# A change to a kernel

A Trainium2 kernel in raw Bass. Each change is traced through the code before it is run; then its result is given, and at the end why.

## The inputs

From the reference program:

~~~python
D_MODEL = 1024
BATCH = 1
SEQ = 512
DEPTH = 2
DEC_BATCH = 1
DEC_SEQ = 64
PAST_LEN = 1024
CHUNK = 64
N_PREV_CHUNKS = 8
N_BAND = N_PREV_CHUNKS + 1
BAND_ROWS = N_PREV_CHUNKS * CHUNK
D_MIX = D_MODEL
HEADS_A = 8
HEAD_DIM_A = 64
WIDTH_A = HEADS_A * HEAD_DIM_A
HEADS_R = 4
HEAD_DIM_R = 128
WIDTH_R = HEADS_R * HEAD_DIM_R
N_PROJ = 3 * WIDTH_A + 4 * WIDTH_R
REL_CLIP = 2 * CHUNK
D_FF = -(-8 * D_MODEL // (3 * 256)) * 256
ROPE_BASE = 10000.0
RMS_EPS = 1e-6
GN_EPS = 1e-5
NEG_INF = -1e30
kernel_name = "hybrid_band_attn_retention_stream_step"
_drawn_inputs = setup_inputs
def setup_inputs(seed: int = 0) -> dict:
    key = jax.random.key(seed)
    ks = jax.random.split(key, 16)
    a_rows = min(BAND_ROWS, PAST_LEN)
    nrm = lambda k, shape, s: jax.random.normal(k, shape, jnp.float32) * s
    return {
        "x_prompt": nrm(ks[0], (BATCH, SEQ, D_MODEL), 1.0),
        "x_sample": nrm(ks[1], (DEC_BATCH, DEC_SEQ, D_MODEL), 1.0),
        "cache_a_k": nrm(ks[2], (DEPTH, DEC_BATCH, a_rows, HEADS_A, HEAD_DIM_A), 1.0),
        "cache_a_v": nrm(ks[3], (DEPTH, DEC_BATCH, a_rows, HEADS_A, HEAD_DIM_A), 1.0),
        "state_ret": nrm(ks[4], (DEPTH, DEC_BATCH, HEADS_R, HEAD_DIM_R, HEAD_DIM_R), 0.5),
        "norm_mix": 1.0 + nrm(ks[5], (DEPTH, D_MODEL), 0.02),
        "w_in": nrm(ks[6], (DEPTH, D_MODEL, N_PROJ), D_MODEL ** -0.5),
        "q_norm": 1.0 + nrm(ks[7], (DEPTH, HEAD_DIM_A), 0.02),
        "k_norm": 1.0 + nrm(ks[8], (DEPTH, HEAD_DIM_A), 0.02),
        "rel_table": nrm(ks[9], (DEPTH, HEADS_A, 2 * REL_CLIP + 1), 0.1),
        "ret_norm": 1.0 + nrm(ks[10], (DEPTH, WIDTH_R), 0.02),
        "w_out": nrm(ks[11], (DEPTH, D_MIX, D_MODEL), D_MIX ** -0.5),
        "norm_ffn": 1.0 + nrm(ks[12], (DEPTH, D_MODEL), 0.02),
        "w_gate": nrm(ks[13], (DEPTH, D_MODEL, D_FF), D_MODEL ** -0.5),
        "w_up": nrm(ks[14], (DEPTH, D_MODEL, D_FF), D_MODEL ** -0.5),
        "w_down": nrm(ks[15], (DEPTH, D_FF, D_MODEL), D_FF ** -0.5),
    }
def setup_inputs(seed=0):
    import zlib
    import numpy as np
    out = dict(_drawn_inputs(seed))
    spreads = {}
    factors = {'q_norm': 8.0,
     'k_norm': 2.693,
     'rel_table': 4.834,
     'ret_norm': 4.476,
     'norm_ffn': 2.759,
     'cache_a_k': 8.0,
     'cache_a_v': 8.0}
    for name, (base, spread) in spreads.items():
        noise = np.random.default_rng([zlib.crc32(name.encode()), seed]).standard_normal(out[name].shape)
        drawn = base * np.exp(spread * noise) if base else spread * noise
        out[name] = __import__('jax').numpy.asarray(drawn.astype(out[name].dtype))
    for name, factor in factors.items():
        out[name] = (out[name] * factor).astype(out[name].dtype)
    return out
~~~

## The kernel

This version passes the check below. Parts that the changes do not touch are left out, as marked.

~~~python
import concourse.bass as bass
from concourse import mybir
from contextlib import ExitStack
F32 = mybir.dt.float32
F32R = mybir.dt.float32r
ALU = mybir.AluOpType
ACT = mybir.ActivationFunctionType
P = 128
DEPTH = 2
D = 1024
KD = D // P
SEQ, DEC, PAST = 512, 64, 1024
TOK = SEQ + DEC
HALF = TOK // 2
QT = SEQ // P
TT = QT + 1
HA, DA = 8, 64
HR, DR = 4, 128
WA, WR = HA * DA, HR * DR
# ... lines 20 to 24 left out
U_IN = (3 * WA + 4 * WR) // P
U_OUT = D // P
U_GROUP = 2 * FT + U_OUT
U_LAYER = U_IN + U_OUT + GROUPS * U_GROUP
RING = 2
STRIP = 5 * P
LINE = STRIP + P - 1
GAINS = 2 * KD + 2 + WR // P
EV = RING + KD
RMS_EPS, GN_EPS = 1e-6, 1e-5
MASKED = 1e30
C_ID = 0
C_COS = C_ID + P
C_SIN = C_COS + SEQ
C_QDEC = C_SIN + SEQ
C_KDEC = C_QDEC + HR * DEC
C_ROT = C_KDEC + TT * HR
C_SEL = C_ROT + 4
C_ONE = C_SEL + 2 * WA // P * 16
C_EPS = C_ONE + 1
C_ALL = C_EPS + 2
# ... lines 46 to 49 left out
def rows(t):
    return P if t < QT else DEC
# ... lines 52 to 56 left out
    return bass.AP(tensor=ap.tensor, offset=ap.offset + step * (n - 1), ap=dims)
def build(nc, x_prompt, x_sample, cache_k, cache_v, state_in, norm_mix, w_in, q_norm, k_norm, rel_table,
# ... lines 59 to 61 left out
    with ctx:
# ... lines 63 to 65 left out
        A_MIX = A_X + KD * ROW
        A_SH = A_MIX + 2 * KD * ROW
# ... lines 68 to 74 left out
        mix = place("mix", [P, KD, 2, TOK], F32R, A_MIX)
# ... lines 76 to 87 left out
        dmask = place("dmask", [P, RING, SEQ], F32, A_S2 + RING * STRIP * 4)
        s_in = place("s_in", [P, HR, DR], F32, A_S2 + RING * STRIP * 4 + RING * SEQ * 4)
        assert A_S2 + RING * STRIP * 4 + RING * SEQ * 4 + HR * DR * 4 <= A_W
        gate = qk[:, 4:8, :]
        kd_tok = place("kd_tok", [P, RING, TT, P], F32, A_SH)
        st_tmp = place("st_tmp", [P, 2, DR], F32, A_SH + 5120)
        st_swap = place("st_swap", [P, 2, DR], F32, A_SH + 6144)
        st_out = place("st_out", [P, RING, 2, DR], F32, A_SH + 7168)
# ... lines 96 to 103 left out
        def sb(name, shape, dt=F32):
            return ctx.enter_context(nc.sbuf_tensor(name, shape, dt))
        cst = sb("cst", [P, C_ALL])
# ... lines 107 to 109 left out
        work = sb("work", [P, 3, TOK])
        pt = sb("pt", [P, RING, SEQ])
        o_tok = sb("o_tok", [P, RING, TT, P])
        qd = sb("qd", [P, RING, DEC])
# ... lines 114 to 120 stand in the diff
        least = sb("least", [P, 4])
        sums = sb("sums", [P, RING, TT])
        rsum = sb("rsum", [P, RING, TT])
        bn = sb("bn", [P, TT, 6])
        mv = sb("mv", [P, TT, 2])
        gnr = sb("gnr", [P, TT])
        gni = sb("gni", [P, TT])
        ps = ctx.enter_context(nc.psum_tensor("ps", [P, 8, 512], F32))
# ... lines 129 to 131 left out
        hi_done, lo_done, w_used, evacuated = sem("hi_done"), sem("lo_done"), sem("w_used"), sem("evacuated")
        ident_in, const_in, gains_in, gains_ps, gains_set, gain_cur = (sem(n) for n in (
            "ident_in", "const_in", "gains_in", "gains_ps", "gains_set", "gain_cur"))
        rel_in, line_made, line_out = sem("rel_in"), sem("line_made"), sem("line_out")
        x_ps = sem("x_ps")
        x_in = [sem(f"x_in{s}") for s in range(2)]
        h_hi, h_lo, sq_done, sq_sum = sem("h_hi"), sem("h_lo"), sem("sq_done"), sem("sq_sum")
        half_ps, half_out = sem("half_ps"), sem("half_out")
# ... lines 140 to 144 left out
        ret_ready, tok_ps, tok_evac, g_silu = (sem(n) for n in ("ret_ready", "tok_ps", "tok_evac", "g_silu"))
# ... lines 146 to 155 left out
        dmask_loaded = [sem(f"dmask_loaded{s}") for s in range(RING)]
        state_loaded = sem("state_loaded")
        kd_ps, kd_evac, r_ps, decayed, sv_done, qd_ready = (sem(n) for n in (
            "kd_ps", "kd_evac", "r_ps", "decayed", "sv_done", "qd_ready"))
        bn_parts, bn_done, gn_root, gn_inv, gn_normed, or_ps, or_done, or_hi, or_lo = (sem(n) for n in (
            "bn_parts", "bn_done", "gn_root", "gn_inv", "gn_normed", "or_ps", "or_done", "or_hi", "or_lo"))
        st_ps, st_sum, st_swapped, st_done = (sem(n) for n in ("st_ps", "st_sum", "st_swapped", "st_done"))
        st_stored = [sem(f"st_stored{s}") for s in range(RING)]
# ... lines 164 to 167 left out
        ident = cst[:, C_ID:C_ID + P]
# ... lines 169 to 177 left out
        def wait_apart(eng, *waits):
            for semaphore, count in waits:
                eng.wait_ge(semaphore, count)
            eng.sem_inc(passed[eng.engine], 1)
        FIRST_OUT = U_IN
        FIRST_FFN = U_IN + U_OUT
        DOWN = 2 * FT
        ITEMS_A = [(h, t) for h in range(HA) for t in range(TT)]
        ITEMS_R = [(h, t) for h in range(HR) for t in range(TT)]
# ... lines 187 to 199 stand in the diff
            for s in range(2):
# ... lines 201 to 208 stand in the diff
                sp.dma_start(w_raw[:, slot, 0:k, :], src).then_inc(raw_loaded[slot], 16)
            with sp.Fori(0, DEPTH) as l:
# ... lines 211 to 219 left out
                    load_out(0, s)
                sp.wait_ge(tok_evac, 3 * TT * l + TT)
                sp.dma_start(nv_prompt[l, 0].rearrange("(t p) h d -> p t (h d)", p=P), va[:, 0:QT, :]).then_inc(va_out, 16)
                sp.dma_start(nv_sample[l, 0].rearrange("p h d -> p (h d)"), va[0:DEC, QT, :]).then_inc(va_out, 16)
                def load_mask(h):
                    if h >= RING:
                        sp.wait_ge(decayed, NR * l + TT * (h - RING + 1))
                    sp.dma_start(dmask[:, h % RING, :], decay[h]).then_inc(dmask_loaded[h % RING], 16)
                for h in range(RING):
                    load_mask(h)
                for h in range(HR):
                    sp.wait_ge(st_done, HR * l + h + 1)
                    for i, dst in enumerate((ns_prompt, ns_sample)):
                        sp.dma_start(dst[l, 0, h], st_out[:, h % RING, i, :]).then_inc(st_stored[h % RING], 16)
                    if h + RING < HR:
                        load_mask(h + RING)
                with sp.Fori(1, U_OUT // 2) as c2:
                    c = 2 * c2
                    for s in range(2):
                        load_out(c, s)
# ... lines 240 to 258 left out
        def _(pool):
# ... lines 260 to 263 left out
            with pool.Fori(0, DEPTH) as l:
# ... lines 265 to 275 left out
                def load_cached_keys(p):
                    if p:
                        wait_apart(pool, (kct_ps, HA // 2 * l + p))
                    pool.dma_start(kc_tok[:], cache_of(cache_k, p)).then_inc(kc_loaded, 16)
                def load_cached_values(p):
                    if p >= RING:
                        wait_apart(pool, (pv_done, NA * l + 2 * TT * (p - RING + 1)))
                    pool.dma_start(vc_tok[:, p % RING, :, :], cache_of(cache_v, p)).then_inc(vc_loaded[p % RING], 16)
                wait_apart(pool, (w_used, U_LAYER * l + RING))
                for h in range(RING):
                    load_strip(h)
                pool.dma_start(s_in[:], state_in[l, 0].rearrange("h d e -> d h e")).then_inc(state_loaded, 16)
                for h in range(RING):
                    mask_strip(h)
                wait_apart(pool, (qk_normed, 8 * l + 8))
# ... lines 291 to 297 left out
                for h in range(RING, HA):
                    load_strip(h)
                    mask_strip(h)
                    p = h // 2 + 1
                    if h % 2 and p < HA // 2:
                        load_cached_keys(p)
                        load_cached_values(p)
        @block.scalar
        def _(eng):
            def hi(slot, count, n, k):
                eng.wait_ge(raw_loaded[slot], count)
                eng.wait_ge(w_used, n + 1)
                nc.scalar.activation(w_hi[:, slot, 0:k, :], w_raw[:, slot, 0:k, :], ACT.Copy).then_inc(hi_done, 1)
            def norm_in(l, which, dst, k):
                eng.wait_ge(evacuated, x_count(l, which) + k + 1)
# ... lines 313 to 326 left out
            for l in range(DEPTH):
                r = GAINS * l
                eng.dma_start(gain_rows[r:r + KD, :], norm_mix[l].rearrange("(k p) -> k p", p=P)).then_inc(gains_in, 16)
                eng.dma_start(gain_rows[r + KD:r + 2 * KD, :], norm_ffn[l].rearrange("(k p) -> k p", p=P)).then_inc(gains_in, 16)
                for i, src in enumerate((q_norm, k_norm)):
                    for half in range(2):
# ... lines 333 to 338 stand in the diff
                    hi(n % 2, 16 * (U_LAYER // 2) * l + 16 * (n // 2 + 1), U_LAYER * l + n, k)
                unit_hi(0)
                eng.wait_ge(gain_cur, l + 1)
# ... lines 342 to 348 left out
                for n in range(8):
                    if n >= 2:
                        unit_hi(n + 1)
                    eng.wait_ge(evacuated, U_LAYER * l + n + EV + 1)
# ... lines 353 to 358 stand in the diff
                nc.scalar.activation(qk_root_col[:, SEQ:TOK], ps[0:16, 7, 0:DEC], ACT.Sqrt, scale=1.0 / DA,
                                     bias=cst[0:16, C_EPS:C_EPS + 1]).then_inc(qk_root, 1)
                unit_hi(12)
                def half_unit(i):
                    if i % 2 == 0:
                        unit_hi(FIRST_HALF + i // 2 + 1)
# ... lines 365 to 371 left out
                def cache_keys(p):
                    eng.wait_ge(kct_ps, HA // 2 * l + p + 1)
                    nc.scalar.activation(kc_t[:], ps[:, 3, :], ACT.Copy).then_inc(kct_evac, 1)
                def attn_out(p):
                    eng.wait_ge(ot_ps, HA // 2 * l + p + 1)
                    nc.scalar.activation(q_rev[:, p, 0:SEQ].rearrange("p (t q) -> p t q", t=QT),
# ... lines 378 to 385 stand in the diff
                        cache_keys(k // 10)
# ... lines 387 to 393 left out
                    nc.scalar.activation(work[0:r, k % 3, 0:w], work[0:r, k % 3, 0:w], ACT.Exp, scale=-1.0,
                                         bias=least[0:r, k % 4:k % 4 + 1],
                                         accum_out=sums[0:r, h % 2, t:t + 1]).then_inc(exped, 1)
                eng.wait_ge(ka_out, 32 * l + 32)
                for t in range(TT):
                    tok_copy(l, 2, vr, t)
                def attn_hi(p):
# ... lines 401 to 434 stand in the diff
                    def group_hi(i, s, k=KD):
                        hi(s, 8 * U_LAYER * l + 8 * i + (8 * (FIRST_FFN + U_GROUP * g - s) + 16),
                           U_LAYER * l + i + (FIRST_FFN + U_GROUP * g), k)
                    def silu(f):
                        eng.wait_ge(evacuated, U_LAYER * l + 2 * f + (FIRST_FFN + U_GROUP * g + EV + 1))
# ... lines 440 to 444 left out
                    def gate_up(f, early=False):
# ... lines 446 to 448 left out
                        if not early:
                            group_hi(2 * f + 2, 0)
# ... lines 451 to 457 stand in the diff
                    with eng.Fori(1, FT - 1) as f:
# ... lines 459 to 475 left out
        def _(dve):
# ... lines 477 to 498 left out
            def rms_rows(l, which):
                dve.wait_ge(rms_bcast, 2 * l + which + 1)
                nc.vector.tensor_copy(row_f[:, 0:SEQ], ps[:, 7, :])
                nc.vector.tensor_copy(row_f[:, SEQ:TOK], ps[:, 6, P:P + DEC]).then_inc(rms_row, 1)
# ... lines 503 to 518 stand in the diff
            nc.vector.tensor_scalar(line[:, 0:far], line[:, 2 * TOK + 2 * REL:2 * TOK + 2 * REL + 1].to_broadcast([DEPTH * HA, far]),
# ... lines 520 to 532 stand in the diff
                    norm_lo(l, 0, mix, k)
# ... lines 534 to 540 left out
                    scaled(U_LAYER * l + n, n % 2, qk[:, n, :])
# ... lines 542 to 547 stand in the diff
                last.then_inc(rope_rows, 1)
# ... lines 549 to 555 left out
                unit_lo(12)
# ... lines 557 to 566 stand in the diff
                    if n < FIRST_HALF + 8:
                        if i >= 2:
                            dve.wait_ge(ret_ready, 16 * l + i - 1)
                        dst, H = qk_ret[:, n - FIRST_HALF, c], P // 2
# ... lines 571 to 577 stand in the diff
                        if i == 16 + half:
                            dve.wait_ge(ret_ready, 16 * l + 16)
                        dst = vt[:, j, c] if j < 4 else gate[:, j - 4, c]
                        nc.vector.tensor_tensor(dst, bank, row_f[:, c], ALU.mult).then_inc(out, 1)
# ... lines 582 to 631 left out
                def head_normalise(h):
                    dve.wait_ge(exped, NA * l + TT * (h + 1))
                    nc.vector.reciprocal(rsum[:, h % 2, 0:QT], sums[:, h % 2, 0:QT])
                    nc.vector.reciprocal(rsum[0:DEC, h % 2, QT:TT], sums[0:DEC, h % 2, QT:TT]).then_inc(sums_inv, 1)
                    dve.wait_ge(sums_inv, HA * l + h + 1)
                    dve.wait_ge(pv_done, NA * l + TT * (h + 1))
                    p, c = h // 2, DA * (h % 2)
                    if p >= RING:
                        dve.wait_ge(ot_ps, HA // 2 * l + p - 1)
                    nc.vector.tensor_tensor(o_tok[:, p % 2, 0:QT, c:c + DA],
                                            ps[:, 6 + h % 2, 0:QT * DA].rearrange("p (t d) -> p t d", t=QT),
                                            rsum[:, h % 2, 0:QT].unsqueeze(2).to_broadcast([P, QT, DA]), ALU.mult)
                    nc.vector.tensor_scalar(o_tok[0:DEC, p % 2, QT, c:c + DA], ps[0:DEC, 6 + h % 2, QT * DA:TT * DA],
                                            rsum[0:DEC, h % 2, QT:TT], None, ALU.mult).then_inc(o_normed, 1)
                def attn_lo(p):
# ... lines 647 to 658 stand in the diff
                    h, t = ITEMS_R[k]
                    r, w = rows(t), P * (t + 1) if t < QT else DEC
                    c = SEQ - w if t < QT else SEQ - P
                    dve.wait_ge(r_ps, NR * l + k + 1)
# ... lines 663 to 666 left out
                    nc.vector.tensor_tensor(work[0:r, k % 3, 0:w], ps[0:r, 2 + k % 2, 0:w], dmask[0:r, h % RING, c:c + w],
                                            ALU.mult).then_inc(decayed, 1)
                def query_decay(h):
                    dve.wait_ge(ret_ready, 16 * l + 16)
                    if h >= RING:
                        dve.wait_ge(sv_done, NR * l + TT * (h - RING + 1))
# ... lines 673 to 679 stand in the diff
                        last = nc.vector.bn_stats(bn[0:rows(t), t, :], ret_tile(h, t))
# ... lines 681 to 685 left out
                def group_normalise(h):
# ... lines 687 to 692 left out
                    for t in range(TT):
                        last = nc.vector.tensor_scalar(o_tok[0:rows(t), h % 2, t, :], ret_tile(h, t), mv[0:rows(t), t, 0:1],
                                                       gni[0:rows(t), t:t + 1], ALU.subtract, ALU.mult)
# ... lines 696 to 702 stand in the diff
                                                   ALU.mult, ALU.mult).then_inc(or_done, 1)
                def gated_lo(h):
                    dve.wait_ge(or_hi, HR * l + h + 1)
                    nc.vector.tensor_tensor(mix[:, 4 + h, 1, :], gate[:, h, :], mix[:, 4 + h, 0, :].bitcast(F32), ALU.subtract).then_inc(or_lo, 1)
                def states(h):
                    H = P // 2
                    dve.wait_ge(st_ps, HR * l + h + 1)
                    nc.vector.tensor_copy(st_tmp[:, 0, :], ps[:, 1, P:2 * P])
                    nc.vector.scalar_tensor_tensor(st_tmp[:, 1, :], s_in[:, h, :], float(gamma(h) ** DEC), ps[:, 1, 2 * P:3 * P],
                                                   ALU.mult, ALU.add).then_inc(st_sum, 1)
                    dve.wait_ge(st_sum, HR * l + h + 1)
                    if h >= RING:
                        dve.wait_ge(st_stored[h % RING], 32 * (HR // RING) * l + 32 * (h // RING))
                    for i in range(2):
                        c = C_ROT + 2 * i + 1
                        nc.vector.tensor_scalar(st_swap[0:H, i, :], st_tmp[H:P, i, :], cst[H:P, c:c + 1], None, ALU.mult)
                        last = nc.vector.tensor_scalar(st_swap[H:P, i, :], st_tmp[0:H, i, :], cst[0:H, c:c + 1], None, ALU.mult)
                    last.then_inc(st_swapped, 1)
                    dve.wait_ge(st_swapped, HR * l + h + 1)
                    for i in range(2):
                        c = C_ROT + 2 * i
                        last = nc.vector.scalar_tensor_tensor(st_out[:, h % RING, i, :], st_tmp[:, i, :], cst[:, c:c + 1],
                                                              st_swap[:, i, :], ALU.mult, ALU.add)
# ... lines 726 to 764 stand in the diff
                        lo(s, U_LAYER * l + i + first, k)
# ... lines 766 to 812 left out
        def _(pe):
            PASSES = ((w_hi, 0), (w_hi, 1), (w_lo, 0))
            def unit(n, slot, nk, src, ready=None, bank=None, midway=None):
                pe.wait_ge(lo_done, n + RING + 1)
                if bank is None:
                    pe.wait_ge(evacuated, n + EV - 1)
                    bank = 2 * slot
                for k in range(nk):
                    if ready:
                        ready(k)
                    if midway and k == nk // 2:
                        midway()
                    for i, (w, part) in enumerate(PASSES):
                        for half in range(2):
                            last = nc.tensor.matmul(ps[:, bank + half, 0:HALF], w[:, slot, k, :],
                                                    src[:, k, part, HALF * half:HALF * half + HALF],
# ... lines 829 to 834 stand in the diff
                                            start=True, stop=True)
# ... lines 836 to 850 left out
            pe.sem_inc(w_used, RING)
# ... lines 852 to 859 stand in the diff
                    r = rows(t)
# ... lines 861 to 871 stand in the diff
                def mix_ready(k):
                    pe.wait_ge(h_lo, 2 * KD * l + k + 1)
# ... lines 874 to 891 left out
                def half_unit(i):
                    n, half = FIRST_HALF + i // 2, i % 2
                    if half == 0:
                        pe.wait_ge(lo_done, U_LAYER * l + n + RING + 1)
# ... lines 896 to 907 stand in the diff
                def spread_roots(i):
# ... lines 909 to 997 left out
                def pair_out(p):
                    pe.wait_ge(o_normed, HA * l + 2 * p + 2)
                    pe.wait_ge(biased, NA * l + min(2 * TT * (p + 1) + QT, NA))
                    for t in range(TT):
                        r = rows(t)
                        dst = ps[:, 2, tok(t)] if t < QT else ps[:, 3, 0:DEC]
                        last = nc.tensor.transpose(dst, o_tok[0:r, p % 2, t, :], ident[0:r, 0:r])
# ... lines 1005 to 1012 stand in the diff
                        scores(k)
                    if 0 <= k - 2 < NA:
                        probs(k - 2)
                    if 0 <= k - 3 < NA:
# ... lines 1017 to 1030 stand in the diff
                    last.then_inc(kd_ps, 1)
                def ret_scores(k):
# ... lines 1033 to 1043 left out
                def ret_values(k):
# ... lines 1045 to 1049 left out
                    if t < QT:
                        for s in range(t + 1):
                            last = nc.tensor.matmul(ps[:, 4 + h % 2, P * t:P * t + P], work[:, k % 3, P * s:P * s + P], v[:, s, :],
# ... lines 1053 to 1064 stand in the diff
                    nc.tensor.matmul(ps[:, 1, 2 * P:3 * P], kd_tok[0:DEC, h % 2, QT, :], v[0:DEC, QT, :],
# ... lines 1066 to 1072 stand in the diff
                        last = nc.tensor.transpose(dst, o_tok[0:r, h % 2, t, :], ident[0:r, 0:r])
                    last.then_inc(or_ps, 1)
                pe.wait_ge(ot_out, HA // 2 * l + HA // 2)
# ... lines 1076 to 1100 stand in the diff
                    for s in range(2):
                        unit(U_LAYER * l + c + (FIRST_OUT + s), s, KD, mix)
                def ffn_ready(k):
                    pe.wait_ge(h_lo, 2 * KD * l + KD + k + 1)
# ... lines 1105 to 1136 left out
    half = DR // 2
# ... lines 1138 to 1145 left out
    scale = DR ** -0.5
    decay = np.zeros((HR, P, SEQ))
# ... lines 1148 to 1173 left out
    const, spread, decay = tables()
# ... lines 1175 to 1184 left out
~~~

## The check

Each version is built for the chip and then run in the instruction-level simulator with its race detector on. The run must end, and the outputs must be finite and agree with the reference within bounds. A version can fail by a data race, a semaphore race, a deadlock, NaN or inf, wrong values, a read of memory that it has not written, or a refusal by the build. The simulator fills memory that was never written with NaN and refuses most reads of bytes that still belong to an earlier tile.

## Change 1, to the kernel above

~~~diff
--- before.py
+++ after.py
@@ -114,7 +114,7 @@
         spread = sb("spread", [16, KD * P])
         qk_root_col, qk_col = work[0:16, 1, :], work[0:16, 2, :]
         gain_rows = pt[0:DEPTH * GAINS, 0, 0:P]
-        gains = sb("gains", [P, DEPTH, GAINS])
+        gains = sb("gains", [P, DEPTH + 1, GAINS])
         gain = sb("gain", [P, GAINS])
         root = sb("root", [P, TT])
         inv = sb("inv", [P, TT])
@@ -187,13 +187,16 @@
         NA, NR = len(ITEMS_A), len(ITEMS_R)
         STEPS_A = NA + 4
         FIRST_HALF = 3 * WA // P
-        HALVES = 2 * (U_IN - FIRST_HALF)
+        UNITS_H = U_IN - FIRST_HALF
         PRE = 6
+        STEPS_R = NR + TT
+        AT_A = [k for k in range(NA) if k % 10 in (0, 3, 4, 7)] + [NA, NA + 2]
+        AT_R = [k for k in range(NR - 2) if k % TT in (0, TT - 1) and k > 1 and k < NR - TT + 1] + [NR + 2, NR + 3]
+        FIRST_R = PRE + len(AT_A)
+        assert FIRST_R + len(AT_R) == 2 * UNITS_H and FIRST_R == 2 * (UNITS_H - HR)
         NORM_ORDER = [j + 4 * i for j in range(4) for i in range(2)]
-        def halves_before(k):
-            if k > NA:
-                return min(HALVES, HALVES - 2 + (k - NA))
-            return PRE + (HALVES - 2 - PRE) * k // NA
+        def half_bank(i):
+            return i % 2 if i < FIRST_R else 6 + i % 2
         @block.sync
         def _(sp):
             sp.dma_start(cst[:, C_ID:C_ID + P], const[:, C_ID:C_ID + P]).then_inc(ident_in, 16)
@@ -201,8 +204,6 @@
                 c = slice(D // 2 * s, D // 2 * s + D // 2)
                 sp.dma_start(stage[:, 0:QT, c], x_prompt[0].rearrange("(t p) d -> p t d", p=P)[:, :, c]).then_inc(x_in[s], 16)
                 sp.dma_start(stage[0:DEC, QT, c], x_sample[0][:, c]).then_inc(x_in[s], 16)
-            sp.dma_start(cst[:, P:C_ALL], const[:, P:C_ALL]).then_inc(const_in, 16)
-            sp.dma_start(spread[:], spread_in).then_inc(const_in, 16)
             def load(slot, n, src, k):
                 sp.wait_ge(hi_done, n + 1)
                 sp.wait_ge(lo_done, n + 1)
@@ -333,6 +334,8 @@
                         eng.dma_start(gain_rows[r + 2 * KD + i:r + 2 * KD + i + 1, DA * half:DA * half + DA],
                                        src[l:l + 1, :]).then_inc(gains_in, 16)
                 eng.dma_start(gain_rows[r + 2 * KD + 2:r + GAINS, :], ret_norm[l].rearrange("(k p) -> k p", p=P)).then_inc(gains_in, 16)
+            eng.dma_start(cst[:, P:C_ALL], const[:, P:C_ALL]).then_inc(const_in, 16)
+            eng.dma_start(spread[:], spread_in).then_inc(const_in, 16)
             eng.sem_inc(hi_done, RING)
             with eng.Fori(0, DEPTH) as l:
                 def unit_hi(n, k=KD):
@@ -353,6 +356,7 @@
                     nc.scalar.activation(mix_sq[:, n, :], qk[:, n, :], ACT.Square).then_inc(sq_done, 1)
                 for n in range(9, 12):
                     unit_hi(n)
+                eng.wait_ge(line_out, 16)
                 eng.wait_ge(qk_stat, l + 1)
                 nc.scalar.activation(qk_root_col[:, 0:SEQ], ps[0:16, 6, :], ACT.Sqrt, scale=1.0 / DA,
                                      bias=cst[0:16, C_EPS:C_EPS + 1])
@@ -378,8 +382,8 @@
                                          backwards(ps[:, 2, :].rearrange("p (t q) -> p t q", t=QT), P), ACT.Copy)
                     nc.scalar.activation(q_rev[:, p, SEQ:TOK], backwards(ps[:, 3, 0:DEC], DEC), ACT.Copy).then_inc(ot_out, 1)
                 for k in range(STEPS_A + 1):
-                    for i in range(halves_before(k), halves_before(k + 1)):
-                        half_unit(i)
+                    if k in AT_A:
+                        half_unit(PRE + AT_A.index(k))
                     if k >= 14 and (k - 14) % 10 == 0:
                         attn_out((k - 14) // 10)
                     if k % 10 == 0 and k < NA:
@@ -401,34 +405,46 @@
                     eng.wait_ge(w_used, U_LAYER * l + U_IN + RING)
                     eng.wait_ge(ot_out, HA // 2 * l + p + 1)
                     nc.scalar.activation(mix[:, p, 0, :], q_rev[:, p, :], ACT.Copy).then_inc(ot_hi, 1)
-                for h in range(HR + 2):
-                    if h == 1:
-                        for n in range(HR):
-                            eng.wait_ge(evacuated, U_LAYER * l + 3 * HR + FIRST_HALF + n + EV + 1)
-                            nc.scalar.activation(gate[:, n, :], gate[:, n, :], ACT.Silu).then_inc(g_silu, 1)
-                    if h < HR:
-                        eng.wait_ge(kd_ps, HR * l + h + 1)
-                        if h >= RING:
-                            eng.wait_ge(st_ps, HR * l + h - 1)
-                        for t in range(TT):
-                            bank, c = (0, P * t) if t < QT else (1, 0)
-                            last = nc.scalar.activation(kd_tok[0:rows(t), h % 2, t, :], ps[0:rows(t), bank, c:c + P], ACT.Copy,
-                                                        scale=cst[0:rows(t), C_KDEC + HR * t + h:C_KDEC + HR * t + h + 1])
-                        last.then_inc(kd_evac, 1)
-                        attn_hi(h)
-                    if 1 <= h <= HR:
-                        eng.wait_ge(bn_done, HR * l + h)
-                        nc.scalar.activation(gnr[:, 0:QT], mv[:, 0:QT, 1], ACT.Sqrt, bias=cst[:, C_EPS + 1:C_EPS + 2])
-                        nc.scalar.activation(gnr[0:DEC, QT:TT], mv[0:DEC, QT:TT, 1], ACT.Sqrt,
-                                             bias=cst[0:DEC, C_EPS + 1:C_EPS + 2]).then_inc(gn_root, 1)
-                        eng.wait_ge(or_done, HR * l + h)
-                        nc.scalar.activation(mix[:, 3 + h, 0, :], gate[:, h - 1, :], ACT.Copy).then_inc(or_hi, 1)
+                def ret_keys(h):
+                    eng.wait_ge(kd_ps, HR * l + h + 1)
+                    if h >= RING:
+                        eng.wait_ge(st_ps, HR * l + h - 1)
+                    for t in range(TT):
+                        bank, c = (0, P * t) if t < QT else (1, 0)
+                        last = nc.scalar.activation(kd_tok[0:rows(t), h % 2, t, :], ps[0:rows(t), bank, c:c + P], ACT.Copy,
+                                                    scale=cst[0:rows(t), C_KDEC + HR * t + h:C_KDEC + HR * t + h + 1])
+                    last.then_inc(kd_evac, 1)
+                def group_root(h):
+                    eng.wait_ge(bn_done, HR * l + h + 1)
+                    nc.scalar.activation(gnr[:, 0:QT], mv[:, 0:QT, 1], ACT.Sqrt, bias=cst[:, C_EPS + 1:C_EPS + 2])
+                    nc.scalar.activation(gnr[0:DEC, QT:TT], mv[0:DEC, QT:TT, 1], ACT.Sqrt,
+                                         bias=cst[0:DEC, C_EPS + 1:C_EPS + 2]).then_inc(gn_root, 1)
+                def gate_silu_of(h):
+                    eng.wait_ge(evacuated, U_LAYER * l + U_IN - HR + h + EV + 1)
+                    nc.scalar.activation(gate[:, h, :], gate[:, h, :], ACT.Silu).then_inc(g_silu, 1)
+                def ret_hi(h):
+                    eng.wait_ge(or_done, HR * l + h + 1)
+                    nc.scalar.activation(mix[:, 4 + h, 0, :], gate[:, h, :], ACT.Copy).then_inc(or_hi, 1)
+                for k in range(STEPS_R + 1):
+                    h, i = k // TT, k % TT
+                    if k in AT_R:
+                        half_unit(FIRST_R + AT_R.index(k))
+                    if i == 0 and h < HR:
+                        ret_keys(h)
+                    if i == 1 and 1 <= h < HR:
+                        gate_silu_of(h - 1)
+                    if i == 2 and h >= 1:
+                        group_root(h - 1)
+                gate_silu_of(HR - 1)
+                for p in range(HA // 2):
+                    attn_hi(p)
+                for h in range(HR):
+                    ret_hi(h)
                 eng.wait_ge(va_out, 32 * l + 32)
                 for s in range(RING):
                     eng.wait_ge(st_stored[s], 2 * 16 * HR // RING * l + 2 * 16 * HR // RING)
                 for c in range(U_OUT):
-                    if c + 1 < U_OUT:
-                        unit_hi(FIRST_OUT + c + 1)
+                    unit_hi(FIRST_OUT + c + 1)
                     norm_in(l, 1, ffn, c)
                     square_in(l, 1, ffn_sq, c)
                 for g in range(GROUPS):
@@ -451,7 +467,6 @@
                         act_high(f)
                         group_hi(2 * f + 3, 1)
                     if g == 0:
-                        group_hi(0, 0)
                         group_hi(1, 1)
                         rms_sqrt(l, 1)
                     gate_up(0, early=g == 0)
@@ -503,16 +518,6 @@
                 dve.wait_ge(rms_row, 2 * l + which + 1)
             dve.sem_inc(lo_done, RING)
             dve.sem_inc(evacuated, RING)
-            for k in range(KD):
-                b = 4 + 2 * (k % 2)
-                dve.wait_ge(x_ps, k + 1)
-                nc.vector.tensor_copy(x[:, k, 0:SEQ], ps[:, b, :])
-                nc.vector.tensor_copy(x[:, k, SEQ:TOK], ps[:, b + 1, 0:DEC]).then_inc(evacuated, 1)
-            dve.wait_ge(gains_ps, 1)
-            cols = ps[:, 0, 0:DEPTH * GAINS].rearrange("p (l g) -> p l g", l=DEPTH)
-            nc.vector.tensor_copy(gains[:], cols).then_inc(gains_set, 1)
-            dve.wait_ge(gains_set, 1)
-            nc.vector.tensor_scalar(gains[:, :, 2 * KD], cols[:, :, 2 * KD], -(DA ** -0.5), None, ALU.mult).then_inc(gains_set, 1)
             dve.wait_ge(rel_in, 16)
             line = work[0:DEPTH * HA].rearrange("p a b -> p (a b)")
             far = LINE - (2 * REL - 1)
@@ -520,13 +525,24 @@
                                     -1.0, None, ALU.mult)
             nc.vector.tensor_scalar(line[:, far:LINE], backwards(line[:, 2 * TOK + 1:2 * TOK + 2 * REL], 2 * REL - 1),
                                     -1.0, None, ALU.mult).then_inc(line_made, 1)
-            dve.wait_ge(gains_set, 2)
-            dve.wait_ge(line_out, 16)
+            nc.vector.memset(gains[:, DEPTH, :], 0.0)
+            cols = ps[:, 0, 0:DEPTH * GAINS].rearrange("p (l g) -> p l g", l=DEPTH)
+            for k in range(KD):
+                b = 4 + 2 * (k % 2)
+                if k == KD // 2:
+                    dve.wait_ge(gains_ps, 1)
+                    nc.vector.tensor_copy(gains[:, 0:DEPTH, :], cols).then_inc(gains_set, 1)
+                    dve.wait_ge(gains_set, 1)
+                    nc.vector.tensor_scalar(gains[:, 0:DEPTH, 2 * KD], cols[:, :, 2 * KD], -(DA ** -0.5), None,
+                                            ALU.mult).then_inc(gains_set, 1)
+                    dve.wait_ge(gains_set, 2)
+                    nc.vector.tensor_copy(gain[:], gains[:, 0, :]).then_inc(gain_cur, 1)
+                dve.wait_ge(x_ps, k + 1)
+                nc.vector.tensor_copy(x[:, k, 0:SEQ], ps[:, b, :])
+                nc.vector.tensor_copy(x[:, k, SEQ:TOK], ps[:, b + 1, 0:DEC]).then_inc(evacuated, 1)
             with dve.Fori(0, DEPTH) as l:
                 def unit_lo(n, k=KD):
                     lo(n % 2, U_LAYER * l + n, k)
-                dve.wait_ge(const_in, 32)
-                nc.vector.tensor_copy(gain[:], gains[:, bass.ds(l, 1), :].rearrange("p a b -> p (a b)")).then_inc(gain_cur, 1)
                 dve.wait_ge(gain_cur, l + 1)
                 unit_lo(0)
                 for k in range(KD):
@@ -542,6 +558,7 @@
                 unit_lo(3)
                 projected(U_LAYER * l + 2)
                 nc.vector.tensor_tensor(halves(qk[:, 2, :]), ps[:, 4:6, 0:HALF], halves(row_f[:]), ALU.mult).then_inc(evacuated, 1)
+                dve.wait_ge(const_in, 32)
                 for dst, table in ((rcos, cos), (rsin, sin)):
                     nc.vector.tensor_tensor(dst[:, 0:SEQ], row_f[:, 0:SEQ], table, ALU.mult)
                     last = nc.vector.tensor_tensor(dst[:, SEQ:TOK], row_f[:, SEQ:TOK], table[:, 0:DEC], ALU.mult)
@@ -557,10 +574,10 @@
                 def half_unit(i):
                     n, half = FIRST_HALF + i // 2, i % 2
                     c = slice(HALF * half, HALF * half + HALF)
-                    bank = ps[:, half, 0:HALF]
+                    bank = ps[:, half_bank(i), 0:HALF]
                     if half == 0:
                         unit_lo(n + 1)
-                        dve.wait_ge(half_ps, (U_IN - FIRST_HALF) * l + n - FIRST_HALF + 1)
+                        dve.wait_ge(half_ps, UNITS_H * l + n - FIRST_HALF + 1)
                     else:
                         projected(U_LAYER * l + n)
                     out = evacuated if half else half_out
@@ -571,7 +588,7 @@
                         nc.vector.tensor_tensor(dst, bank, rcos[:, c], ALU.mult)
                         nc.vector.tensor_tensor(vt[0:H, 0, c], bank[H:P, :], rsin[H:P, c], ALU.mult)
                         nc.vector.tensor_tensor(vt[H:P, 0, c], bank[0:H, :], rsin[0:H, c], ALU.mult).then_inc(out, 1)
-                        dve.wait_ge(*(out, U_LAYER * l + n + EV + 1) if half else (out, (U_IN - FIRST_HALF) * l + n - FIRST_HALF + 1))
+                        dve.wait_ge(*(out, U_LAYER * l + n + EV + 1) if half else (out, UNITS_H * l + n - FIRST_HALF + 1))
                         nc.vector.tensor_tensor(dst, dst, vt[:, 0, c], ALU.add).then_inc(ret_ready, 1)
                     else:
                         j = n - FIRST_HALF - 8
@@ -647,12 +664,12 @@
                     dve.wait_ge(ot_hi, HA // 2 * l + p + 1)
                     nc.vector.tensor_tensor(mix[:, p, 1, :], q_rev[:, p, :], mix[:, p, 0, :].bitcast(F32), ALU.subtract).then_inc(ot_lo, 1)
                 for k in range(STEPS_A):
-                    for i in range(halves_before(k), halves_before(k + 1)):
-                        half_unit(i)
+                    if k in AT_A:
+                        half_unit(PRE + AT_A.index(k))
+                    if k >= 8 and (k - 8) % 5 == 0 and (k - 8) // 5 < HA:
+                        head_normalise((k - 8) // 5)
                     if k < NA:
                         add_bias(k)
-                    if k >= 8 and (k - 8) % 5 == 0 and (k - 8) // 5 < HA:
-                        head_normalise((k - 8) // 5)
                     if 0 <= k - 2 < NA:
                         probs_out(k - 2)
                 def mask_scores(k):
@@ -673,7 +690,7 @@
                     nc.vector.tensor_tensor(qd[:, h % RING, :], qk_ret[:, h, SEQ:TOK],
                                             cst[:, C_QDEC + DEC * h:C_QDEC + DEC * h + DEC], ALU.mult).then_inc(qd_ready, 1)
                 def ret_tile(h, t):
-                    return ps[:, 4 + h % 2, P * t:P * t + P] if t < QT else ps[0:DEC, 6 + h % 2, 0:P]
+                    return ps[:, 4 + h % 2, P * t:P * t + P] if t < QT else ps[0:DEC, 1, 3 * P:4 * P]
                 def group_stats(h):
                     dve.wait_ge(sv_done, NR * l + TT * (h + 1))
                     for t in range(TT):
@@ -696,7 +713,8 @@
                     last.then_inc(gn_normed, 1)
                 def gated(h):
                     dve.wait_ge(or_ps, HR * l + h + 1)
-                    dve.wait_ge(g_silu, HR * l + HR)
+                    dve.wait_ge(st_ps, HR * l + min(h + 2, HR))
+                    dve.wait_ge(g_silu, HR * l + h + 1)
                     g = gain[:, 2 * KD + 2 + h:2 * KD + 3 + h]
                     nc.vector.scalar_tensor_tensor(gate[:, h, 0:SEQ], ps[:, 0, :], g, gate[:, h, 0:SEQ], ALU.mult, ALU.mult)
                     nc.vector.scalar_tensor_tensor(gate[:, h, SEQ:TOK], ps[:, 1, 0:DEC], g, gate[:, h, SEQ:TOK],
@@ -726,39 +744,40 @@
                     last.then_inc(st_done, 1)
                 dve.wait_ge(state_loaded, 16 * l + 16)
                 dve.wait_ge(pt_ps, NA * l + NA)
-                for k in range(NR + 7):
+                for k in range(STEPS_R + 1):
                     h, i = k // TT, k % TT
+                    if k in AT_R:
+                        half_unit(FIRST_R + AT_R.index(k))
                     if i == 0 and h >= 2:
                         gated(h - 2)
+                    if i == 0 and 1 <= h <= HR:
+                        states(h - 1)
                     if i == 0 and h < HR:
                         query_decay(h)
                     if k < NR:
                         mask_scores(k)
-                    if i == 1 and h >= 2:
-                        gated_lo(h - 2)
-                    if i == 1 and h < HR:
-                        attn_lo(h)
                     if i == 2 and 1 <= h <= HR:
                         group_stats(h - 1)
                     if i == 3 and 1 <= h <= HR:
                         group_normalise(h - 1)
-                    if i == 4 and h < HR:
-                        states(h)
+                for p in range(HA // 2):
+                    attn_lo(p)
+                for h in range(HR):
+                    gated_lo(h)
                 def add_to_x(n, s, c):
                     projected(n)
                     xc = x[:, bass.ds(c, 1), :].rearrange("p o (a b) -> p (o a) b", a=2)
                     nc.vector.tensor_tensor(xc, dense(s), xc, ALU.add).then_inc(evacuated, 1)
                 for c in range(U_OUT):
-                    if c + 1 < U_OUT:
-                        unit_lo(FIRST_OUT + c + 1)
-                    add_to_x(U_LAYER * l + FIRST_OUT + c, c % 2, c)
+                    unit_lo(FIRST_OUT + c + 1)
+                    add_to_x(U_LAYER * l + FIRST_OUT + c, c % 2 if c else 3, c)
                     if c:
                         norm_lo(l, 1, ffn, c - 1)
                     if c > 1:
                         add_square(l, 1, ffn_sq, c - 1)
-                unit_lo(FIRST_FFN)
                 norm_lo(l, 1, ffn, KD - 1)
                 add_square(l, 1, ffn_sq, KD - 1)
+                nc.vector.tensor_copy(gain[:], gains[:, bass.ds(l + 1, 1), :].rearrange("p a b -> p (a b)")).then_inc(gain_cur, 1)
                 for g in range(GROUPS):
                     first = FIRST_FFN + U_GROUP * g
                     def group_lo(i, s, k=KD):
@@ -829,6 +848,7 @@
                                                     start=k == 0 and i == 0, stop=k == nk - 1 and i == 2)
                 last.then_inc(w_used, 1)
             def rms_sums(l, which, sq):
+                pe.wait_ge(const_in, 32)
                 pe.wait_ge(sq_sum, (KD - 1) * (2 * l + which + 1))
                 for t in range(TT):
                     last = nc.tensor.matmul(ps[0:rows(t), 6, t:t + 1], sq[:, 0, tok(t)], cst[:, C_ONE:C_ONE + 1],
@@ -852,8 +872,12 @@
             pe.wait_ge(ident_in, 16)
             for k in range(KD):
                 b = 4 + 2 * (k % 2)
-                if k % 4 == 0:
-                    pe.wait_ge(x_in[k // 4], 32)
+                if k == KD // 2:
+                    pe.wait_ge(gains_in, 16 * 7 * DEPTH)
+                    n = DEPTH * GAINS
+                    nc.tensor.transpose(ps[:, 0, 0:n], gain_rows, ident[0:n, 0:n]).then_inc(gains_ps, 1)
+                if k % (KD // 2) == 0:
+                    pe.wait_ge(x_in[k // (KD // 2)], 32)
                 if k >= 2:
                     pe.wait_ge(evacuated, RING + k - 1)
                 for t in range(TT):
@@ -861,11 +885,8 @@
                     dst = ps[:, b, tok(t)] if t < QT else ps[:, b + 1, 0:DEC]
                     last = nc.tensor.transpose(dst, stage[0:r, t, P * k:P * k + P], ident[0:r, 0:r])
                 last.then_inc(x_ps, 1)
-            pe.wait_ge(gains_in, 16 * 7 * DEPTH)
-            n = DEPTH * GAINS
-            nc.tensor.transpose(ps[:, 0, 0:n], gain_rows, ident[0:n, 0:n]).then_inc(gains_ps, 1)
             pe.wait_ge(gains_set, 2)
-            pe.wait_ge(const_in, 32)
+            pe.wait_ge(evacuated, EV)
             with pe.Fori(0, DEPTH) as l:
                 def in_unit(n, slot, ready=None):
                     unit(U_LAYER * l + n, slot, KD, mix, ready)
@@ -896,12 +917,12 @@
                     if i < 2:
                         pe.wait_ge(evacuated, U_LAYER * l + n - 2 + EV + 1)
                     elif half == 0:
-                        pe.wait_ge(half_out, (U_IN - FIRST_HALF) * l + n - FIRST_HALF)
+                        pe.wait_ge(half_out, UNITS_H * l + n - FIRST_HALF)
                     else:
                         pe.wait_ge(evacuated, U_LAYER * l + n - 1 + EV + 1)
                     for k in range(KD):
                         for j, (w, part) in enumerate(PASSES):
-                            last = nc.tensor.matmul(ps[:, half, 0:HALF], w[:, n % 2, k, :],
+                            last = nc.tensor.matmul(ps[:, half_bank(i), 0:HALF], w[:, n % 2, k, :],
                                                     mix[:, k, part, HALF * half:HALF * half + HALF],
                                                     start=k == 0 and j == 0, stop=k == KD - 1 and j == 2)
                     last.then_inc(w_used if half else half_ps, 1)
@@ -1005,8 +1026,8 @@
                     last.then_inc(ot_ps, 1)
                 pe.wait_ge(evacuated, U_LAYER * l + FIRST_HALF + EV)
                 for k in range(STEPS_A):
-                    for i in range(halves_before(k), halves_before(k + 1)):
-                        half_unit(i)
+                    if k in AT_A:
+                        half_unit(PRE + AT_A.index(k))
                     if k % (2 * TT) == 0 and k < NA:
                         cache_keys(k // (2 * TT))
                     if k < NA:
@@ -1017,14 +1038,14 @@
                         values(k - 3)
                     if k >= 13 and (k - 13) % 10 == 0:
                         pair_out((k - 13) // 10)
-                pe.wait_ge(evacuated, U_LAYER * l + U_IN + EV)
+                pe.wait_ge(evacuated, U_LAYER * l + U_IN - HR + EV)
                 pe.wait_ge(o_normed, HA * l + HA)
                 to_tokens(l, 2, vt)
                 def ret_keys(h):
                     if h >= 2:
                         pe.wait_ge(or_done, HR * l + h - 1)
-                    elif h == 1:
-                        pe.wait_ge(st_sum, HR * l + 1)
+                    if h:
+                        pe.wait_ge(st_sum, HR * l + h)
                     for t in range(TT):
                         dst = ps[:, 0, tok(t)] if t < QT else ps[0:DEC, 1, 0:P]
                         last = nc.tensor.transpose(dst, qk_ret[:, 4 + h, tok(t)], ident)
@@ -1053,12 +1074,20 @@
                                                     start=s == 0, stop=s == t)
                     else:
                         pe.wait_ge(qd_ready, HR * l + h + 1)
-                        nc.tensor.matmul(ps[0:DEC, 6 + h % 2, 0:P], qd[:, h % RING, :], s_in[:, h, :], start=True, stop=False)
-                        last = nc.tensor.matmul(ps[0:DEC, 6 + h % 2, 0:P], work[0:DEC, k % 3, 0:DEC], v[0:DEC, QT, :],
+                        if h + 1 < HR:
+                            pe.wait_ge(kd_evac, HR * l + h + 2)
+                        else:
+                            pe.wait_ge(or_done, HR * l + h)
+                            pe.wait_ge(st_sum, HR * l + h + 1)
+                        out = ps[0:DEC, 1, 3 * P:4 * P]
+                        nc.tensor.matmul(out, qd[:, h % RING, :], s_in[:, h, :], start=True, stop=False)
+                        last = nc.tensor.matmul(out, work[0:DEC, k % 3, 0:DEC], v[0:DEC, QT, :],
                                                 start=False, stop=True)
                     last.then_inc(sv_done, 1)
                 def ret_states(h):
                     pe.wait_ge(kd_evac, HR * l + h + 1)
+                    if h:
+                        pe.wait_ge(gn_normed, HR * l + h)
                     v = vr[:, :, DR * h:DR * h + DR]
                     for t in range(QT):
                         nc.tensor.matmul(ps[:, 1, P:2 * P], kd_tok[:, h % 2, t, :], v[:, t, :], start=t == 0, stop=t == QT - 1)
@@ -1066,7 +1095,7 @@
                                      start=True, stop=True).then_inc(st_ps, 1)
                 def ret_out(h):
                     pe.wait_ge(gn_normed, HR * l + h + 1)
-                    pe.wait_ge(st_sum, HR * l + min(h + 2, HR))
+                    pe.wait_ge(st_sum, HR * l + h + 1)
                     for t in range(TT):
                         r = rows(t)
                         dst = ps[:, 0, tok(t)] if t < QT else ps[:, 1, 0:DEC]
@@ -1076,25 +1105,28 @@
                 pe.wait_ge(tok_evac, 3 * TT * l + 3 * TT)
                 pe.wait_ge(ret_ready, 16 * l + 16)
                 pe.wait_ge(state_loaded, 16 * l + 16)
-                for k in range(NR + 5):
+                for k in range(STEPS_R):
                     h, i = k // TT, k % TT
+                    if k in AT_R:
+                        half_unit(FIRST_R + AT_R.index(k))
                     if i == 0 and h < HR:
                         ret_keys(h)
                     if k < NR:
                         ret_scores(k)
                     if 0 <= k - 2 < NR:
                         ret_values(k - 2)
-                    if i == 3 and h < HR:
-                        ret_states(h)
                     if i == 4 and h >= 1:
                         ret_out(h - 1)
-                pe.wait_ge(or_done, HR * l + HR)
+                    if i == 4 and h < HR:
+                        ret_states(h)
                 def mixed(k):
                     if k < 4:
                         pe.wait_ge(ot_lo, HA // 2 * l + k + 1)
                     else:
                         pe.wait_ge(or_lo, HR * l + k - 3)
-                unit(U_LAYER * l + FIRST_OUT, 0, KD, mix, mixed)
+                pe.wait_ge(evacuated, U_LAYER * l + U_IN + EV)
+                unit(U_LAYER * l + FIRST_OUT, 0, KD, mix, mixed, bank=6)
+                pe.wait_ge(or_done, HR * l + HR)
                 unit(U_LAYER * l + FIRST_OUT + 1, 1, KD, mix)
                 with pe.Fori(1, U_OUT // 2) as c2:
                     c = 2 * c2
~~~

### Trace

1. The diff in order.
- `gains` grows to `[P, DEPTH + 1, GAINS]`, 28.. more words per partition (GAINS = 16 + 2 + 4 = 22, so 88 bytes).
- `halves_before` goes. `AT_A`, `AT_R`, `FIRST_R`, `STEPS_R`, `UNITS_H` and `half_bank` come in (banks 0/1, then 6/7).
- The constants' DMAs (`const_in`) move from sync to scalar. The `line_out` wait moves from vector to scalar.
- Scalar: the half units follow `AT_A`/`AT_R`. The retention loop is split into `ret_keys`, `group_root`, `gate_silu_of`, `ret_hi`. `unit_hi` runs one unit further in the out projection.
- Vector: the line is built first, gains are copied at k = 4, and `gain` is refilled after the out projection, ahead of the FFN loop. The `const_in` wait sits before the rope rows. `ret_tile` for t = 4 moves to bank 1, columns 384:512. `states`, `attn_lo` and `gated_lo` move, and the waits in `gated` change.
- Tensor: `const_in` in `rms_sums`, the gain transpose at k = 4, half units in both phases, new waits in `ret_keys`, `ret_values` and `ret_states`, and a changed count in `ret_out`. The first out unit uses bank 6.
- The sync engine's per-layer body has no hunk.

2. Counts. U_IN = (1536 + 2048)/128 = 28, FIRST_HALF = 12, UNITS_H = 16, NA = 40, NR = 20. `AT_A` has 16 + 2 = 18 entries, so FIRST_R = 24. `AT_R` is 4, 5, 9, 10, 14, 15, 22, 23, eight entries. 24 + 8 = 32 and 24 = 2·12, so both asserts hold. Step 1's growth figure is simply 22 words, 88 bytes.

3. Prologue. Is bank 0 free when units start? `pe.wait_ge(gains_set, 2)` covers the vector reads of `cols`. `pe.wait_ge(evacuated, EV)` asks for 10, and vector gives RING 2 plus 8 copies = 10. At k = 4 tensor waits `gains_in` before reading `gain_rows` and vector waits `gains_ps`; neither waits on something later. The memset slice of `gains` is written before the layer 1 copy reads index 2.

4. `gain` refill. `gain_cur` is 1 from the prologue, 2 after layer 0, 3 after layer 1, and both readers ask for l + 1. Could scalar still read the old gains? The copy stands after `norm_lo(l, 1, ffn, KD - 1)`; the wait inside that helper is left out, so its exact closing line is not visible.

5. Constants. Does a reader of `cst` beyond the identity precede its load? `rms_sums` waits `const_in` 32 on tensor, and vector waits 32 before reading `cos` and `sin`. The scalar Sqrt for q/k follows `qk_stat`, which tensor's later work raises. `work[0:16, 1, :]` is overwritten by scalar only after `eng.wait_ge(line_out, 16)`. Other early users of `work` in left-out lines are not visible.

6. Bank 1 in retention. It now holds keys (0:128), states (128:384) and the decode tile (384:512).
- `ret_keys(h)` waits `st_sum` h, and from h = 2 `or_done` h − 1.
- The decode values of head h wait `kd_evac` h + 2, so scalar is out of bank 1. For h = 3 they wait `or_done` 3 and `st_sum` 4.
- `ret_states(h)` waits `gn_normed` h, so the decode tile of h − 1 has been read.
- On vector, `gated(h)` waits `st_ps` min(h + 2, 4), which keeps it off tensor's state matmuls.
The Trainium skill's PSUM page says two engines must be kept apart by bank and quadrant; these printed waits do that for the pairs listed.

7. Gates. Unit 24 is evacuated at vector k = 5 and its Silu is at scalar k = 6. Unit 25: 10 and 11. Unit 26: 15 and 16. Unit 27: 23 and after the loop. `gated(0)` at k = 10 needs `g_silu` 1, and `gated(3)` at k = 25 needs 4. Consistent among compute engines.

8. Who feeds the weights of the delayed units? Sync does. `load` begins with `sp.wait_ge(hi_done, n + 1)` and `sp.wait_ge(lo_done, n + 1)`. `lo_done` starts at RING = 2, so after `unit_lo(m)` it reads m + 3. Loading unit n therefore needs `unit_lo(n - 2)`, which is the two-slot reuse of `w_raw`.

9. How far does `lo_done` get before retention in layer 0? The vector half units call `unit_lo(n + 1)` at each even i. The last attention half units are i = 22 and 23 (n = 23), and i = 22 calls `unit_lo(24)`. `lo_done` is 27. Unit 25's lo part is at i = 24, which is `AT_R[0]`, vector step k = 4. Unit 26's is at k = 9, unit 27's at k = 14, unit 28's at k = 22.

10. What does sync do meanwhile? Its printed order is `load_out(0, s)`, then `sp.wait_ge(tok_evac, ...)`, the two `va_out` stores, then `load_mask(h)` for h = 0, 1. `load_out(0, 0)` loads unit 28 and needs `lo_done` ≥ 29, which is `unit_lo(26)`. `load_out(0, 1)` loads unit 29 and needs 30, which is `unit_lo(27)`. Even unit 27's own load needs 28, which is `unit_lo(25)`. With `lo_done` at 27 sync stops before any `dmask` DMA is issued.

11. Can vector reach k = 4 of the retention loop without the mask? At k = 0 it runs `mask_scores(0)`, which multiplies by `dmask[0:r, h % RING, c:c + w]` with h = 0. The wait lines there are left out (663 to 666). The old kernel passes and `dmask_loaded` exists for this load, so a wait on it before that multiply is the natural reading. Without it vector would read a mask that has not been loaded, a failure all the same.

12. The cycle in layer 0: vector k = 0 waits for `dmask_loaded[0]`; sync reaches `load_mask(0)` only after `lo_done` 30; that count needs `unit_lo(27)` at vector k = 14, behind k = 0 in the same in-order stream. Could another issuer break it? The printed `dmask` load is on sync alone, and every printed `unit_lo` of 25 to 27 is on vector. In the old order i = 30, with `unit_lo(28)`, ran at the end of attention (`halves_before` reaches 32 for k > NA), so `lo_done` reached 31 before retention and sync went on.

13. Remaining place: the first out unit in bank 6 with `add_to_x(..., 3, c)`. `dense(s)` is left out; slot 3 reads as banks 6 and 7 if s doubles. Tensor waits `evacuated` U_IN + EV first, which covers unit 27.

14. Weighing: the loop in step 12 does not depend on timing, since each wait is for something later in program order. Step 4 and the early users of `work` are only unseen, not faulty. The forecast is that layer 0 stops at the first retention mask and the run never ends.

Verdict before the run: it deadlocks (chance of passing: 4 in 100).

### Result

The version deadlocked.

~~~text
DeadlockException: Deadlock detected!
simulate(): machine quiescent with 11 timeline(s) still parked — deadlock:
  Core 0: DVE waits for SP, SP waits for DVE.
  The program has branches, so an instruction said to be still to come may never run.
  Core 0: DVE is stuck at I-2513 (TensorTensor, kernel.py:684): dmask_loaded0 (Sem161) is 0 and must be >= 16. SP I-161 (DMACopy, kernel.py:228) would add 16, but comes 17 instructions after I-7176, where SP is stuck; 1 more instruction would add to it.
  Core 0: SP is stuck at I-7176 (FusedRegOps, just before kernel.py:210): lo_done (Sem103) is 27 and must be >= 28. DVE I-1641 (TensorTensor, kernel.py:494) adds 1 on each pass of its loop, and DVE is stuck in that loop at I-2513; 55 more instructions would add to it.
  Core 0: ACT is stuck at I-1101 (Activation, kernel.py:414): kd_ps (Sem164) is 1 and must be >= 2. PE I-5350 (Matmult, kernel.py:1051) adds 1 on each pass of its loop, and PE is stuck in t
~~~

## Trying a fix

Steps 9 to 12 found this cycle: `dmask_loaded0` at 0 of 16 holds DVE, and `lo_done` at 27 of 28 holds SP. The masks, heads 2 and 3 included, need an issuer independent of `unit_lo`; pool's attention work precedes retention and has no weight loads.

~~~diff
--- before.py
+++ after.py
@@ -223,16 +223,8 @@
                 sp.dma_start(nv_prompt[l, 0].rearrange("(t p) h d -> p t (h d)", p=P), va[:, 0:QT, :]).then_inc(va_out, 16)
                 sp.dma_start(nv_sample[l, 0].rearrange("p h d -> p (h d)"), va[0:DEC, QT, :]).then_inc(va_out, 16)
-                def load_mask(h):
-                    if h >= RING:
-                        sp.wait_ge(decayed, NR * l + TT * (h - RING + 1))
-                    sp.dma_start(dmask[:, h % RING, :], decay[h]).then_inc(dmask_loaded[h % RING], 16)
-                for h in range(RING):
-                    load_mask(h)
                 for h in range(HR):
                     sp.wait_ge(st_done, HR * l + h + 1)
                     for i, dst in enumerate((ns_prompt, ns_sample)):
                         sp.dma_start(dst[l, 0, h], st_out[:, h % RING, i, :]).then_inc(st_stored[h % RING], 16)
-                    if h + RING < HR:
-                        load_mask(h + RING)
                 with sp.Fori(1, U_OUT // 2) as c2:
                     c = 2 * c2
@@ -304,4 +296,9 @@
                         load_cached_keys(p)
                         load_cached_values(p)
+                wait_apart(pool, (biased, NA * l + NA))
+                for h in range(HR):
+                    if h >= RING:
+                        wait_apart(pool, (decayed, NR * l + TT * (h - RING + 1)))
+                    pool.dma_start(dmask[:, h % RING, :], decay[h]).then_inc(dmask_loaded[h % RING], 16)
         @block.scalar
         def _(eng):
~~~

Pool waits only for attention's last bias and then for `decayed` before reusing a slot, so no mask waits for a weight load. SP reaches its state stores after `unit_lo(27)` at k = 14, in time for `states(2)` at k = 15. The load order per slot and its counts stay. The risks are tiles in left-out lines that share bytes with retention's tiles, the unseen `dense(3)`, and a race that the deadlock hid. Chance of passing: 76 in 100.

The patched version failed with a data race.

~~~text
RaceCondition: Single-core race (core 0)
WRITE(gain) without proper synchronization with prior op READ(gain) which is DVE instruction #513, but this WRITE is only synchronized with DVE instructions through #512.
Prior Instruction I-2936 : DVE TensorScalarPtr wait:S[h_hi]>=R[DVE_tmp_2285] out=[dt.float32r@ffn_68_set+8640:[[9216, 128], [1, 576]]] in=[dt.float32@x_49_set+4032:[[4608, 128], [1, 576]], dt.float32@gain_set+15:[[22, 128], [1, 1]], dt.float32@ffn_68_set+8064:[[9216, 128], [1, 576]]] op0=AluOpType.mult reverse0=False op1=AluOpType.subtract reverse1=False apply_transpose=False is_tensor_scalar_addr=False is_scalar_tensor_tensor=True is_tensor_tensor_scan=False negate_second_output=False  update:S[h_lo]++1
Current Instruction I-2944 : DVE TensorCopy out=[dt.float32@gain_set:[[22, 128], [1, 22]]] in=[dt.float32@gains_set:R[DVE_tmp_2949][[66, 128], [1, 22]]]  update:S[gain_cur]++1
~~~

### A second try, on top of the first

The first fault is gone: DVE passed retention and reached the refill of `gain`, ahead of the FFN. A race that the deadlock hid now shows. I-2936 reads `gain_set+15`, column KD + 7, for `norm_lo(l, 1, ffn, KD - 1)` and raises `h_lo`. I-2944 is the change's refill `nc.vector.tensor_copy(gain[:], ...)`, which overwrites all 22 columns. The read is DVE #513, and the write is ordered only after #512. Both are on DVE, but queue order alone does not order them, and `add_square` between them does not cover #513. The repair needs a wait or an explicit drain that covers that read's completion. PE's `ffn_ready(k)` waits for `2 * KD * l + KD + k + 1`; with k = KD - 1 that is `2 * KD * l + 2 * KD`. The prologue copy into `gain` precedes every such reader, so it needs no like wait.

~~~diff
--- before.py
+++ after.py
@@ -775,4 +775,5 @@
                 norm_lo(l, 1, ffn, KD - 1)
                 add_square(l, 1, ffn_sq, KD - 1)
+                dve.wait_ge(h_lo, 2 * KD * l + 2 * KD)
                 nc.vector.tensor_copy(gain[:], gains[:, bass.ds(l + 1, 1), :].rearrange("p a b -> p (a b)")).then_inc(gain_cur, 1)
                 for g in range(GROUPS):
~~~

The wait counts DVE's sixteenth `h_lo` increment of the layer, raised by the last reader of `gain`, so the refill is ordered after it. All sixteen are issued earlier on the same engine, so the wait cannot close a cycle. Scalar's matching reads likely end before `h_lo` through the `h_hi` wait. What remains is a further race in the FFN or in layer 1, neither of which has been shown to run. Chance of passing: 84 in 100.

The patched version passed the check.

The run confirms both repairs together, simulated only, not on a chip. The first repair also ran alone and met the race; the second ran only on top of it. The patch cures both faults. Masks 0 and 1 now wait for all 40 biases; no printed line shows that much order is needed. Try 1's "heads 2 and 3 included" is half false: mask 3 is needed at k = 15, after `unit_lo(27)` at k = 14. Its "no mask waits for a weight load" is true only of pool's own queue: through `biased` and `decayed` the masks still follow `unit_lo` calls on vector, which wait for weights, but each such call precedes the first use of that mask. Its remark on scalar in try 2 rests on left-out lines, marked likely.

## Why change 1 failed

The deciding rule comes from the code and the message: a queue passes its waits in program order, so a load stands behind every wait printed before it. In the passing kernel the same SP order was harmless: all 32 half units ran before retention, so `lo_done` reached 31, above the 30 that `load_out(0, 1)` needs. A chip would hang too; the Trainium skill's page on debugging hangs names unsatisfiable semaphore waits as a cause (not run).

The second fault has its own rule, shown by the race detector: a write must be ordered after the completion of earlier reads of the same bytes, also within one engine. Before the change the copy into `gain` stood at the top of the layer, so the FFN lay between it and the last `norm_lo` of the layer before. Tensor's `ffn_ready` waits there for `h_lo`; that vector's waits on tensor's FFN results carry this order on is inferred, since most of those vector lines are left out.

The trace in hindsight. The forecast was right, by the real cause. Steps 9 to 12 decided it, and their counts (27, 28, 29, 30, k = 4, 9, 14, 22) hold; the stop is at unit 27's own load, as step 10 allowed. The message settles the wait that step 11 inferred from left-out lines.
Step 1's "28.. more words" is false: the growth is 22 words, as step 2 says.
Step 14 calls step 4 "only unseen, not faulty". The second message refutes that: the refill of `gain` raced with vector's own `norm_lo`, where step 4 asked only about scalar. The patched version adds the missing `h_lo` wait. Step 13's reading of `dense(3)` was a guess; the patched version passes with that line unchanged.

To carry over. When work is moved later past a phase boundary, recount the semaphores it raises at that boundary, and check each DMA-issuing queue for a load the new phase needs that stands behind a wait on the moved work. When a write is moved up to just behind the last read of the same bytes, check that a wait covers that read, on the same engine too.
